# A change to a kernel

A Trainium2 kernel in Tile. Each change is traced through the code before it is run; then its result is given, and at the end why.

## The inputs

From the reference program:

~~~python
D_MODEL = 1024
BATCH = 1
SEQ = 1024
DEPTH = 1
N_META = 16
BLOCK = 128
PAD = BLOCK - N_META
WINDOW = 128
A_HEADS = 8
A_KV_HEADS = 2
A_HEAD_DIM = 64
B_HEADS = 8
B_HEAD_DIM = 64
B_Q_RANK = 256
B_KV_RANK = 128
IDX_HEADS = 4
IDX_DIM = 64
TOPK_MAX = 256
N_BUCKETS = 32
MAX_DISTANCE = 128
TOTAL_HEADS = A_HEADS + B_HEADS
D_FF = -(-8 * D_MODEL // (3 * 256)) * 256
EPS = 1e-6
NEG = -1e30
IN_WIDTHS = (A_HEADS * A_HEAD_DIM, A_KV_HEADS * A_HEAD_DIM, A_KV_HEADS * A_HEAD_DIM,
             B_Q_RANK, B_KV_RANK, IDX_HEADS * IDX_DIM, IDX_DIM, IDX_HEADS, 2 * D_MODEL)
IN_SPLITS = tuple(sum(IN_WIDTHS[:i + 1]) for i in range(len(IN_WIDTHS) - 1))
D_IN = sum(IN_WIDTHS)
kernel_name = "hybrid_gated_swa_sink_dsa_mla_block"
_drawn_inputs = setup_inputs
def setup_inputs(seed: int = 0) -> dict:
    key = jax.random.key(seed)
    ks = jax.random.split(key, 24)
    f32 = jnp.float32
    def dense(k, shape, fan_in):
        return jax.random.normal(k, shape, f32) * (fan_in ** -0.5)
    def gain(k, shape):
        return 1.0 + 0.05 * jax.random.normal(k, shape, f32)
    return {
        "x": jax.random.normal(ks[0], (BATCH, SEQ, D_MODEL), f32),
        "meta_tokens": jax.random.normal(ks[1], (N_META, D_MODEL), f32),
        "attn_norm_g": gain(ks[2], (DEPTH, D_MODEL)),
        "w_in": dense(ks[3], (DEPTH, D_MODEL, D_IN), D_MODEL),
        "b_gates": 0.02 * jax.random.normal(ks[4], (DEPTH, 2 * D_MODEL), f32),
        "q_norm_g": gain(ks[5], (DEPTH, B_Q_RANK)),
        "kv_norm_g": gain(ks[6], (DEPTH, B_KV_RANK)),
        "w_uq": dense(ks[7], (DEPTH, B_Q_RANK, B_HEADS * B_HEAD_DIM), B_Q_RANK),
        "w_uk": dense(ks[8], (DEPTH, B_KV_RANK, B_HEADS, B_HEAD_DIM), B_KV_RANK),
        "w_uv": dense(ks[9], (DEPTH, B_KV_RANK, B_HEADS, B_HEAD_DIM), B_KV_RANK),
        "idx_k_ln_g": gain(ks[10], (DEPTH, IDX_DIM)),
        "idx_k_ln_b": 0.02 * jax.random.normal(ks[11], (DEPTH, IDX_DIM), f32),
        "sinks": 0.5 * jax.random.normal(ks[12], (DEPTH, A_HEADS), f32),
        "rel_bias": 0.2 * jax.random.normal(ks[13], (N_BUCKETS, TOTAL_HEADS), f32),
        "w_branch_a": dense(ks[14], (DEPTH, A_HEADS * A_HEAD_DIM, D_MODEL), A_HEADS * A_HEAD_DIM),
        "w_branch_b": dense(ks[15], (DEPTH, B_HEADS * B_HEAD_DIM, D_MODEL), B_HEADS * B_HEAD_DIM),
        "w_out": dense(ks[16], (DEPTH, D_MODEL, D_MODEL), D_MODEL),
        "ffn_norm_g": gain(ks[17], (DEPTH, D_MODEL)),
        "w_ffn_gate": dense(ks[18], (DEPTH, D_MODEL, D_FF), D_MODEL),
        "w_ffn_up": dense(ks[19], (DEPTH, D_MODEL, D_FF), D_MODEL),
        "w_ffn_down": dense(ks[20], (DEPTH, D_FF, D_MODEL), D_FF),
        "final_norm_g": gain(ks[21], (D_MODEL,)),
    }
def setup_inputs(seed=0):
    import zlib
    import numpy as np
    out = dict(_drawn_inputs(seed))
    spreads = {}
    factors = {'attn_norm_g': 3.31,
     'b_gates': 8.0,
     'q_norm_g': 8.0,
     'kv_norm_g': 7.14,
     'idx_k_ln_g': 5.895,
     'idx_k_ln_b': 8.0,
     'sinks': 64.0,
     'rel_bias': 2.898,
     'ffn_norm_g': 6.502}
    for name, (base, spread) in spreads.items():
        noise = np.random.default_rng([zlib.crc32(name.encode()), seed]).standard_normal(out[name].shape)
        drawn = base * np.exp(spread * noise) if base else spread * noise
        out[name] = jnp.asarray(drawn.astype(out[name].dtype))
    for name, factor in factors.items():
        out[name] = (out[name] * factor).astype(out[name].dtype)
    return out
~~~

## The kernel

This version passes the check below. Parts that the changes do not touch are left out, as marked.

~~~python
from contextlib import ExitStack, nullcontext
import numpy as np
import concourse.bass as bass
from concourse import mybir
from concourse.masks import make_identity
F32 = mybir.dt.float32
F32R = mybir.dt.float32r
BF = mybir.dt.bfloat16
I32 = mybir.dt.int32
U16 = mybir.dt.uint16
I16 = mybir.dt.int16
AF = mybir.ActivationFunctionType
# ... lines 13 to 16 left out
P = 128
D = 1024
KC = D // P
T = 1024
NB = T // P
NM = 16
C = NM + T
# ... lines 24 to 28 left out
EPS = 1e-6
NBUCK = 32
NT = 383
UNIT = 1024
WOUT_AT = {1: ("11",), 3: ("12",), 5: ("22",), 7: ("21",)}
HALF1 = (4, 5, 6, 7, 0, 1, 2, 3)
WINOGRAD = {"m1": ("11", "11", None, ((0, 0, ALU.add),)), "m2": ("12", "21", None, ((0, 0, ALU.add),)),
            "m3": ("s4", "22", "m5", ((0, 1, ALU.add),)), "m4": ("22", "t4", None, ((1, 0, ALU.subtract),)),
            "m5": ("s1", "t1", None, ((1, 1, ALU.add),)), "m6": ("s2", "t2", "m1", ((0, 1, ALU.add),)),
            "m7": ("s3", "t3", "m6", ((1, 0, ALU.add), (1, 1, ALU.add)))}
# ... lines 39 to 55 left out
ACT_ROWS = ((7, 2), (5, 3))
ONP = (("p", 2), ("dp", 1), ("dp", 1), ("dp", 1), ("p", 2), ("p", 2), ("p", 2), ("p", 2))
WA = dict(tag="wa", unit=512, bufs=6)
# ... lines 59 to 61 left out
def width(j):
    return NM + P * (j + 1)
# ... lines 64 to 71 left out
    res, at = [], 0
# ... lines 73 to 76 left out
def block_kernel(tc, nc, I, out):
    es = ExitStack()
    with es:
        dr = es.enter_context(tc.tile_pool(name="dr", bufs=1, space=DRAM))
        const = es.enter_context(tc.tile_pool(name="const", bufs=1))
        Program(tc, nc, I, out, dr, const).run()
class Program:
    def __init__(self, tc, nc, I, out, dr, const):
        self.tc, self.nc, self.I, self.out, self.dr, self.const = tc, nc, I, out, dr, const
# ... lines 86 to 89 left out
        self.ps_es.close()
        for name, n in (("mm", mm), ("sp", sp), ("tp", tp), ("pv", pv), ("gp", gp)):
            if n:
                pool = self.ps_es.enter_context(self.tc.tile_pool(name=name, bufs=n, space=PSUM, reuse_waits="tile"))
                setattr(self, name, pool)
    def pool(self, name, bufs=1, side=None):
        return self.tc.tile_pool(name=name, bufs=bufs, side=side, reuse_waits="tile")
# ... lines 97 to 111 stand in the diff
        lv = lo.rearrange("p (m e) q -> p m e q", e=2)
        for e in range(2):
            own, other = slice(64 * e, 64 * e + 64), slice(64 - 64 * e, 128 - 64 * e)
            nc.scalar.activation(hv[own, :, e, :], ps[own], AF.Copy, scale=scale)
            nc.vector.scalar_tensor_tensor(lv[:64, :, e, :], ps[own], scale, hv[own, :, e, :].bitcast(F32),
                                           op0=ALU.mult, op1=ALU.subtract)
            nc.gpsimd.tensor_scalar(hv[other, :, e, :], hv[own, :, e, :].bitcast(F32), 1.0, 1.0, op0=ALU.mult, op1=ALU.mult)
# ... lines 119 to 123 left out
    def stack(self, ps, own, dst):
        nc = self.nc
        if own.start == 0:
            nc.scalar.copy(dst[:64], ps[own])
            nc.vector.tensor_sub(dst[64:], ps[own], dst[:64].bitcast(F32))
        else:
            nc.scalar.copy(dst[64:], ps[own])
            nc.gpsimd.tensor_scalar(dst[:64], dst[64:].bitcast(F32), 1.0, 1.0, op0=ALU.mult, op1=ALU.mult)
            nc.vector.tensor_sub(dst[64:], ps[own], dst[64:].bitcast(F32))
    def weights(self, pool, src, tag="w", unit=UNIT, raw_bufs=2, bufs=None, lo_dve=False, size=None, raw_pool=None):
        nc = self.nc
        tags = tag if isinstance(tag, tuple) else [f"{tag}_{nm}" for nm in ("hi", "lo", "raw")]
        srcs = src if isinstance(src, list) else [src]
        p, kc = srcs[0].shape[:2]
        n = sum(a.shape[2] for a in srcs)
        per = min(kc, max(1, unit // n))
        out = []
        for k0 in range(0, kc, per):
            kn = min(per, kc - k0)
            t = []
            for nm, dt, bf in zip(tags, (F32R, F32R, F32), (bufs, bufs, raw_bufs)):
                tl = (raw_pool if raw_pool and dt == F32 else pool).tile([p, size or unit], dt, name=nm, tag=nm, bufs=bf)
                t.append(tl[:, :kn * n].rearrange("p (k n) -> p k n", k=kn))
            at = 0
            for a in srcs:
                nc.sync.dma_start(t[2][:, :, at:at + a.shape[2]], a[:, k0:k0 + kn, :])
                at += a.shape[2]
            nc.scalar.copy(t[0], t[2])
            (nc.vector if lo_dve else nc.gpsimd).tensor_sub(t[1], t[2], t[0].bitcast(F32))
            out += [(t[0][:, k, :], t[1][:, k, :]) for k in range(kn)]
        return out
    def matmul(self, *args, **kw):
        mm = self.nc.tensor.matmul(*args, **kw)
        self.tensor_insts.append(mm.ins)
        return mm
    def transpose(self, *args):
        mm = self.nc.tensor.transpose(*args)
        self.tensor_insts.append(mm.ins)
        return mm
    def mm3(self, ps, terms, after=None, start=True, stop=True, **kw):
        n = len(terms)
        for i, (lh, ll, rh, rl) in enumerate(terms):
            for k, (a, b) in enumerate(((lh, rh), (lh, rl), (ll, rh))):
                first = next(after) if after else None
                with self.tc.issue_after(first) if first else nullcontext():
                    mm = self.matmul(ps, a, b, start=start and i + k == 0, stop=stop and i == n - 1 and k == 2, **kw)
        return mm.ins
    def rsqrt(self, pool, v, n, tag):
        nc = self.nc
        y = pool.tile([P, n], F32, name=f"{tag}_y", tag=f"{tag}_y", bufs=1)
        a = pool.tile([P, n], F32, name=f"{tag}_a", tag=f"{tag}_a", bufs=1)
        nc.gpsimd.tensor_tensor(y, v, self.power[:, :n], op=ALU.pow)
        nc.vector.tensor_mul(a, y, y)
        nc.vector.scalar_tensor_tensor(a, a, -0.5, v, op0=ALU.mult, op1=ALU.mult)
        nc.vector.scalar_tensor_tensor(y, a, 1.5, y, op0=ALU.add, op1=ALU.mult)
        return y
# ... lines 180 to 184 left out
    def setup(self, tmp):
        nc, I, const = self.nc, self.I, self.const
# ... lines 187 to 198 left out
        at = 0
# ... lines 200 to 209 left out
        pt = self.tp.tile([P, 512], F32, name="tp", tag="tp")
        nc.tensor.transpose(pt[:, :rows], raw, self.ident[:rows, :rows])
        nc.vector.tensor_copy(self.vec, pt[:, :rows])
# ... lines 213 to 218 left out
    def setup_late(self):
        nc = self.nc
        nc.vector.tensor_scalar(self.nsink, self.sink, -1.0, None, op0=ALU.mult)
        pt = self.tp.tile([P, 512], F32, name="tp", tag="tp")
        nc.tensor.transpose(pt[:, :2], self.ln, self.ident[:2, :2])
        nc.vector.tensor_copy(self.lnT, pt[:, :2])
    def bias_tables(self, tmp):
        nc, I = self.nc, self.I
# ... lines 227 to 242 left out
    def load_bias(self, dst, k, h=0):
        src = self.bias_dram[k][:, :, :]
        skew = bass.AP(tensor=src.tensor, offset=src.offset + 127 + NT * h, ap=[[8 * NT - 1, P], [NT, dst.shape[1]], [1, 256]])
        self.nc.sync.dma_start(dst, skew)
    def phase1(self):
        nc, I = self.nc, self.I
        self.wq_dram, self.bq_dram = [[[self.dr.tile([P, 512], F32, name=f"{nm}_dram{m}{h}") for h in range(2)] for m in range(4)]
# ... lines 250 to 264 left out
        self.wg = self.xh_es.enter_context(self.pool("wg", side="right"))
# ... lines 266 to 269 left out
        self.xt = [xtp.tile([P, KC, NM + 512], F32R, name=f"xt{i}") for i in range(2)]
# ... lines 271 to 274 left out
        at = [0, 0, 2 * sum(width(j) for j in (5, 4, 2, 1)), 0]
# ... lines 276 to 280 left out
        with self.pool("x") as xp, self.pool("setup") as tmp:
            self.load_x(xp)
            self.setup(tmp)
            self.norm_x(xp)
# ... lines 285 to 287 left out
        self.qnp = wa.enter_context(self.pool("qn"))
        self.wq0 = self.latent_weights()
        with self.pool("idx") as ip:
            self.indexer(ip)
        self.wp = wa.enter_context(self.pool("wa"))
        self.spread_bias()
        n1 = len(self.tensor_insts)
        search = self.select_topk(tk)
# ... lines 296 to 304 stand in the diff
        self.swa_es = ExitStack()
        self.window_setup(self.swa_es.enter_context(self.pool("swa")))
        for g in range(2):
            for b in range(NB):
                self.window_block(g, b, (self.pv, "pv"))
        self.swa_es.close()
        self.gates(0, n1, n2, len(self.tensor_insts))
        self.xt_es.close()
    def load_x(self, xp):
        nc, I = self.nc, self.I
        self.xtiles = {}
        for b in (0, 1, 2, 3, NB, 4, 5, 6, 7):
            n = NM if b == NB else P
            t = self.xtiles[b] = xp.tile([n, D], F32, name=f"x{b}")
# ... lines 319 to 323 left out
    def load_index_weights(self):
        nc, src = self.nc, self.win(1152, 324)
        for k in range(KC):
            raw = self.wg.tile([P, 512], F32, name="wa_raw", tag="wa_raw", bufs=2)[:, :324]
            nc.sync.dma_start(raw, src[:, k])
            hi, lo = self.wi[k]
            nc.scalar.copy(hi, raw)
            nc.gpsimd.tensor_sub(lo, raw, hi.bitcast(F32))
    def gate_weights(self, c):
        return self.weights(self.wg, self.win(1476 + P * c, P), raw_pool=self.wg, unit=512, bufs=WB)
    def norm_x(self, xp):
# ... lines 335 to 347 stand in the diff
                if i % 2 == 0:
                    nc.scalar.activation(junk[0][:n, :], tiles[b], AF.Square, accum_out=ss[:n, i:i + 1])
                else:
# ... lines 351 to 357 stand in the diff
                    nc.scalar.activation(tiles[b], tiles[b], AF.Copy, scale=r[:n, i:i + 1])
                else:
                    nc.vector.tensor_scalar(tiles[b], tiles[b], r[:n, i:i + 1], None, op0=ALU.mult)
            for k in range(KC):
                pool, tag = rings[k % len(rings)]
                pt = pool.tile([P, 512], F32, name=tag, tag=tag)
                for i in range(4):
                    nc.tensor.transpose(pt[:, P * i:P * i + P], tiles[4 * half + i][:, P * k:P * k + P], self.ident)
# ... lines 366 to 371 stand in the diff
                mv = xp.tile([P, KC, NM], F32, name="mv")
                nc.vector.tensor_mul(mv, pt[:, :P].rearrange("p (k t) -> p k t", k=KC),
                                     self.vec[:, gcol:gcol + KC].unsqueeze(2).to_broadcast([P, KC, NM]))
                self.split(mv, *[t[:, :, :NM] for t in self.xt])
    def tok(self, b):
        return slice(0, NM) if b == NB else slice(NM + P * b, NM + P * b + P)
    def x_parts(self, k, c):
        first = NM + 512
# ... lines 380 to 385 left out
    def win(self, lo, n):
        return self.I["w_in"][0][:, lo:lo + n].rearrange("(k p) n -> p k n", p=P)
    def indexer(self, ip):
        nc, I = self.nc, self.I
# ... lines 390 to 396 left out
        for b in [NB] + list(range(NB)):
            n = NM if b == NB else P
            ps = self.mm.tile([P, 512], F32, name="ps", tag="ps")
            lo = 68 if b == NB else 0
            self.mm3(ps[:n, lo:324], self.x_terms(b, w, slice(lo, 324)))
# ... lines 402 to 408 left out
            nc.scalar.copy(dup, ps[:, :256].rearrange("p (h d) -> p h d", h=4).unsqueeze(2).to_broadcast([P, 4, 2, 64]))
            pt = self.tp.tile([P, 512], F32, name="tp", tag="tp")
            for h in range(4):
                self.transpose(pt[:, P * h:P * h + P], dup[:, h].rearrange("p o d -> p (o d)"), self.ident)
            iqts[b] = [wk.tile([P, 4, P], F32R, name=f"{nm}{b}") for nm in ("iqh", "iql")]
            self.split(pt.rearrange("p (h q) -> p h q", h=4), *iqts[b])
        NBP = NB + 1
        mu = ip.tile([P, NBP], F32, name="mu")
        nc.vector.tensor_reduce(mu, ik, axis=AX.X, op=ALU.add)
# ... lines 418 to 422 left out
        nc.vector.tensor_reduce(var, sq, axis=AX.X, op=ALU.add)
        nc.vector.tensor_scalar(var, var, 1.0 / 64, EPS, op0=ALU.mult, op1=ALU.add)
        r = self.rsqrt(ip, var, NBP, "rk")
# ... lines 426 to 430 left out
        for bs in ([NB], [0, 1, 2, 3], [4, 5, 6, 7]):
            pt = self.tp.tile([P, 512], F32, name="tp", tag="tp")
            n = NM if bs[0] == NB else P
            for i, b in enumerate(bs):
                self.transpose(pt[:, n * i:n * i + n], ikd[:n, b].rearrange("p o d -> p (o d)"), self.ident[:n, :n])
            c = slice(self.tok(bs[0]).start, self.tok(bs[-1]).stop)
            nc.vector.tensor_scalar(val[:, c], pt[:, :n * len(bs)], self.lnT[:, 0:1], self.lnT[:, 1:2], op0=ALU.mult, op1=ALU.add)
            nc.scalar.copy(ikT[:, c], val[:, c])
# ... lines 439 to 442 left out
        for j in range(1, NB):
            W = width(j)
            iqt = iqts[j]
            for h in range(4):
# ... lines 447 to 456 left out
                if h == 0:
                    nc.vector.tensor_scalar(s, r[:, :W], wcol, 0.0, op0=ALU.mult, op1=ALU.add)
                else:
                    nc.vector.scalar_tensor_tensor(s, r[:, :W], wcol, s, op0=ALU.mult, op1=ALU.add)
# ... lines 461 to 471 left out
    def latent_weights(self):
        nc, src = self.nc, self.win(768, 256)
        parts = [self.qnp.tile([P, 2, T], F32R, name=f"wq{k}", tag=f"qn{k}", bufs=1).rearrange("p a (k n) -> p (a k) n", n=256)
                 for k in range(2)]
        for k in range(0, KC, 2):
            raw = self.wg.tile([P, 512], F32, name="wa_raw", tag="wa_raw", bufs=2).rearrange("p (k n) -> p k n", k=2)
            nc.sync.dma_start(raw, src[:, k:k + 2, :])
            hi, lo = [t[:, k:k + 2] for t in parts]
            nc.scalar.copy(hi, raw)
            nc.gpsimd.tensor_sub(lo, raw, hi.bitcast(F32))
        return [(parts[0][:, k], parts[1][:, k]) for k in range(KC)]
    def proj_tokens(self, lp):
        nc = self.nc
        NBP = NB + 1
        self.lraw = lp.tile([P, NBP, 384], F32, name="lraw")
        junk = lp.tile([P, 256], F32, name="junk")
        ss = lp.tile([P, 2 * NBP], F32, name="ssq")
        nc.vector.memset(ss, 1.0)
        for part in range(2):
            n0 = 256 if part == 0 else 128
            cols = [self.win(640, 128), self.win(1024, 128)]
            w = self.weights(self.wp, raw_pool=self.wg, src=cols, **WA) if part else self.wq0
            for b in list(range(NB)) + ([NB] if part else []):
                n = NM if b == NB else P
                ps = self.bank()
                self.mm3(ps[:n, :256], self.x_terms(b, w, slice(0, 256)))
                src = ps[:n, 256 - n0:256]
                nc.scalar.activation(junk[:n, :n0], src, AF.Square, accum_out=ss[:n, NBP * part + b:NBP * part + b + 1])
                nc.scalar.copy(self.lraw[:n, b, 256 * part:256 * part + n0], src)
                if part:
                    vraw = lp.tile([P, P], F32, name="vraw", tag="vraw", bufs=3)
                    nc.scalar.copy(vraw[:n], ps[:n, :P])
                    nc.sync.dma_start(self.wv_dram[:n, b], vraw[:n])
            half = ss[:, NBP * part:NBP * part + NBP]
            nc.vector.tensor_scalar(half, half, 1.0 / n0, EPS, op0=ALU.mult, op1=ALU.add)
        rlat = self.rsqrt(lp, ss, 2 * NBP, "rlat")
        for b in [NB] + list(range(NB)):
            n = NM if b == NB else P
            for part, cc in list(enumerate((slice(0, 256), slice(256, 384))))[b // NB:]:
                r = rlat[:n, part * NBP + b:part * NBP + b + 1]
                self.scaled = nc.vector.tensor_scalar(self.lraw[:n, b, cc], self.lraw[:n, b, cc], r, None, op0=ALU.mult).ins
    def latents(self, lp):
        nc, raw = self.nc, self.lraw
        self.ck = [lp.tile([P, C], F32R, name=f"ck{k}") for k in range(2)]
        self.qn = [self.qnp.tile([P, 2, T], F32R, name=f"qn{k}", tag=f"qn{k}", bufs=1) for k in range(2)]
        scales = [self.vec[:, self.col["q_norm_g"] + c:][:, :1] for c in range(2)] + [self.vec[:, self.col["kv_norm_g"]:][:, :1]]
        for bs in ([NB], [0, 1, 2, 3], [4, 5, 6, 7]):
            n = NM if bs[0] == NB else P
            c0 = 2 if n == NM else 0
            for c in range(c0, 3):
                pt = self.tp.tile([P, 512], F32, name="tp", tag="tp")
                for i, b in enumerate(bs):
# ... lines 524 to 530 stand in the diff
        return pool.tile([P, 512], F32, name=tag, tag=tag)
    def stored(self, lp, ps, dst, scale=None):
        n, m = ps.shape
        t = lp.tile([P, 512], F32, name="st", tag="st", bufs=4)[:n, :m]
        if scale is None:
            self.nc.scalar.copy(t, ps)
        else:
            self.nc.scalar.activation(t, ps, AF.Copy, scale=scale)
        self.nc.sync.dma_start(dst, t)
    def sparse_inputs(self, lp):
        I, ck, qn = self.I, self.ck, self.qn
        kw = dict(raw_pool=self.wg, **WA)
        wuq = self.weights(self.wp, I["w_uq"][0].rearrange("(k p) n -> p k n", p=P), **kw)
        wuk = self.weights(self.wp, I["w_uk"].rearrange("o c h d -> c o (h d)"), **kw)
        wuv = self.weights(self.wp, I["w_uv"].rearrange("o c h d -> c o (h d)"), **kw)
        for m in range(4):
            wc = slice(P * m, P * m + P)
            for h in range(2):
                ps = self.bank()
                c = slice(512 * h, 512 * h + 512)
                self.mm3(ps, [(wuq[k][0][:, wc], wuq[k][1][:, wc], qn[0][:, k, c], qn[1][:, k, c]) for k in range(2)])
                self.stored(lp, ps, self.bq_dram[m][h])
            at = 0
            for n in SPL:
                ps = self.bank()
                self.mm3(ps[:, :n], [(wuk[0][0][:, wc], wuk[0][1][:, wc], ck[0][:, at:at + n], ck[1][:, at:at + n])])
                self.stored(lp, ps[:, :n], self.bk_dram[m][:, at:at + n])
                at += n
        for b in range(NB + 1):
            n, c = NM if b == NB else P, self.tok(b)
            ps = self.bank()
            self.mm3(ps[:n], [(ck[0][:, c], ck[1][:, c], *wuv[0])])
            self.stored(lp, ps[:n], self.bv_dram[:n, b])
    def feature_cols(self, ps, w, wcols, lo, n, after=None):
# ... lines 565 to 570 stand in the diff
            ps = self.bank()
# ... lines 572 to 584 stand in the diff
    def window_setup(self, ap):
        nc = self.nc
        NBP = NB + 1
        self.ap = ap
        self.bt_a = ap.tile([P, 8, 256], F32, name="bt_a")
        self.load_bias(self.bt_a, 0)
        self.window_masks()
# ... lines 592 to 596 left out
        for n, bs in ((NM, slice(NB, NBP)), (P, slice(0, NB))):
            nc.sync.dma_start(raw[:n, bs].rearrange("p b h d -> p b (h d)"), self.wv_dram[:n, bs])
            nc.scalar.copy(va[:n, bs, :, 0, :], raw[:n, bs])
            nc.vector.tensor_sub(va[:n, bs, :, 1, :], raw[:n, bs], va[:n, bs, :, 0, :].bitcast(F32))
# ... lines 601 to 604 left out
    def stacked(self, pool, dst, src, bufs=1):
        nc = self.nc
        raw = pool.tile([P, (NB + 1) * P], F32, name="kraw", tag="kraw", bufs=bufs)[:, :C]
        self.doubled(raw, src)
        nc.scalar.copy(dst, raw)
        nc.vector.tensor_sub(dst[64:], raw[64:], dst[64:].bitcast(F32))
    def window_queries(self, g, u):
        nc, ap = self.nc, self.ap
        raw = ap.tile([P, 4, 256], F32, name="qraw", tag="qraw", bufs=1)
        for m in range(2):
            src = self.wq_dram[2 * g + m][u // 2][:, 256 * (u % 2):256 * (u % 2) + 256]
            self.doubled(raw[:, 2 * m:2 * m + 2], src.rearrange("(e d) q -> d e q", e=2))
        hi, lo = ap.tile([P, 4, 256], F32R, name="qhi", tag="qhi", bufs=2), self.qlo_a[u % 2]
        nc.scalar.copy(hi, raw)
        (nc.gpsimd if g + u else nc.vector).tensor_sub(lo[:64], raw[:64], hi[:64].bitcast(F32))
        return hi, lo
    def window_block(self, g, b, accp):
# ... lines 622 to 625 left out
        qc = slice(P * (b % 2), P * (b % 2) + P)
        W = 144 if b == 0 else 256
        k0 = NM + P * (b - 1) if b else 0
        pr = ap.tile([P, 4, 256], F32, name="pa", tag="pa", bufs=NPA)
        nm = ap.tile([P, 4], F32, name="nma", tag="nma", bufs=3)
        for hp in range(2):
            ps = self.sp.tile([P, 512], F32, name="s", tag="s")
            for e in range(2):
# ... lines 634 to 637 left out
                nc.vector.tensor_tensor_reduce(out=pr[:, h, :W], in0=s, in1=self.bt_a[:, 4 * g + h, 256 - W:], scale=-1.0,
                                               scalar=self.nsink[:, 4 * g + h:4 * g + h + 1], op0=ALU.add, op1=ALU.min,
                                               accum_out=nm[:, h:h + 1])
# ... lines 641 to 644 left out
        for h in range(4):
            nc.scalar.activation(pr[:, h, :W], pr[:, h, :W], AF.Exp, bias=nm[:, h:h + 1], scale=-1.0, accum_out=su[:, h:h + 1])
# ... lines 647 to 651 left out
        tiles = [(NB, 0, NM), (0, NM, P)] if b == 0 else [(b - 1, 0, P), (b, P, P)]
        for i, (blk, at, n) in enumerate(tiles):
            pt = self.tp.tile([P, 512], F32, name="tp", tag="tp")
            for h in range(4):
                self.transpose(pt[:n, P * h:P * h + P], pr[:, h, at:at + n], self.ident)
            t = [ap.tile([P, 512], F32R, name=nm_, tag=nm_, bufs=2) for nm_ in ("pth", "ptl")]
            if n == NM:
                for k in range(2):
                    self.clear(t[k])
            self.split(pt[:n], t[0][:n], t[1][:n])
# ... lines 662 to 667 left out
    def merge_heads(self, acc, o):
        nc = self.nc
        a = acc.rearrange("p (c e) q -> p c e q", e=2)
        for e in range(2):
            d = o[64 * e:64 * e + 64]
            nc.scalar.copy(d, a[64:, :, e, :])
            nc.vector.tensor_add(d, a[:64, :, e, :], d)
    def select_topk(self, ap):
# ... lines 676 to 678 left out
        self.causal(self.mask[0][:, NM:], P, 0, NEG)
# ... lines 680 to 682 left out
        self.lows = [None] + [h.bitcast(U16) for h in self.high[1:]]
        places = {j: i for i, j in enumerate((*DVE_ROWS, *[j for g in ACT_ROWS for j in g]))}
        col = lambda t, j: t[:, places[j]:places[j] + 1]
        nd = len(DVE_ROWS)
        searches = [self.search_act(ap, f"g{i}", g, thr[:, places[g[0]]:places[g[0]] + len(g)]) for i, g in enumerate(ACT_ROWS)]
        searches.append(self.search_dve(ap, DVE_ROWS, thr[:, :nd]))
        for _ in range(16):
# ... lines 690 to 697 stand in the diff
            nc.vector.tensor_scalar(self.mask[j], self.scores[j], col(thr, j), None, op0=ALU.is_gt, op1=ALU.add, accum_out=col(cnt, j))
        nc.vector.tensor_scalar(cnt, cnt, -1.0, float(TOPK), op0=ALU.mult, op1=ALU.add)
        for j in range(1, NB):
            W = width(j)
            s, t = self.scores[j], col(thr, j)
            eq = self.mask[j]
            rank = self.high[j].bitcast(I16)
            nc.vector.tensor_scalar(eq[:, :W], s, t, None, op0=ALU.is_equal)
            nc.vector.tensor_tensor_scan(rank[:, :W], eq[:, :W], eq[:, :W], 0.0, op0=ALU.add, op1=ALU.max)
            nc.vector.scalar_tensor_tensor(eq[:, :W], rank[:, :W], col(cnt, j), eq[:, :W], op0=ALU.is_le, op1=ALU.mult)
            nc.vector.scalar_tensor_tensor(eq[:, :W], s, t, eq[:, :W], op0=ALU.is_gt, op1=ALU.add)
            nc.vector.tensor_scalar(self.mask[j], eq[:, :W], -1.0, -NEG, op0=ALU.add, op1=ALU.mult)
            self.causal(self.mask[j][:, W - P:], P, 0, NEG)
    def low_halves(self, j, equal, sign, base):
        nc = self.nc
        half = self.mask[j].bitcast(U16)
        src = self.scores[j].bitcast(U16).rearrange("p (n e) -> p n e", e=2)[:, :, 0]
        nc.gpsimd.tensor_scalar(half, src, sign, base, op0=ALU.mult, op1=ALU.add)
        nc.vector.scalar_tensor_tensor(self.lows[j], *equal, half, op0=ALU.is_equal, op1=ALU.mult)
    def search_dve(self, ap, rows, thr):
# ... lines 718 to 721 left out
        def count(op, at, src, out=cnt):
            for i, j in enumerate(rows):
                nc.vector.tensor_scalar(self.mask[j], src[j], at[:, i:i + 1], None, op0=op, op1=ALU.add, accum_out=out[:, i:i + 1])
# ... lines 725 to 730 left out
        nc.vector.tensor_scalar(sign, base, -2.0 / 65535, 1.0, op0=ALU.mult, op1=ALU.add)
        count(ALU.is_gt, thr, self.high, need)
        nc.vector.tensor_scalar(need, need, -1.0, float(TOPK), op0=ALU.mult, op1=ALU.add)
        for i, j in enumerate(rows):
            c = slice(i, i + 1)
            self.low_halves(j, (self.high[j], thr[:, c]), sign[:, c], base[:, c])
        nc.vector.memset(low, 32768.0)
        for k in range(15, -1, -1):
            count(ALU.is_ge, low, self.lows)
            nc.vector.tensor_sub(cnt, cnt, need)
            nc.vector.tensor_scalar(cnt, cnt, 0.0, 0.5 if k else 1.0, op0=ALU.is_ge, op1=ALU.subtract)
            nc.vector.scalar_tensor_tensor(low, cnt, float(1 << k), low, op0=ALU.mult, op1=ALU.add)
# ... lines 743 to 746 left out
    def search_act(self, ap, tag, rows, thr):
# ... lines 748 to 758 left out
        def count(src, at, out, scale=1.0):
            for i, j in enumerate(rows):
                nc.scalar.activation(self.mask[j], src[j], AF.Sign, bias=at[:, i:i + 1], scale=scale, accum_out=out[:, i:i + 1])
        def bits(src):
            for k in range(15, -1, -1):
                count(src, b, acc, 2.0 ** -k)
                m = 2.0 if k else 1.0
                g.tensor_scalar(T1, b, m, 1.0, op0=ALU.mult, op1=ALU.add)
# ... lines 767 to 771 left out
        g.tensor_scalar(T0, b, -1.0, 0.5, op0=ALU.mult, op1=ALU.add)
        g.tensor_scalar(b, b, 1.0, -1.0, op0=ALU.mult, op1=ALU.add)
        count(keys, b, acc)
        g.tensor_scalar(base, T0, 0.0, 65535.0, op0=ALU.is_lt, op1=ALU.mult)
        g.tensor_scalar(sign, base, -2.0 / 65535, 1.0, op0=ALU.mult, op1=ALU.add)
        for i, j in enumerate(rows):
            g.tensor_scalar(bar[:, i:i + 1], acc[:, i:i + 1], -1.0, float(2 * TOPK - 2 * width(j)), op0=ALU.mult, op1=ALU.add)
        for i, j in enumerate(rows):
            o = slice(i, i + 1)
# ... lines 781 to 783 left out
        g.tensor_scalar(T1, b, -1.0, 0.5, op0=ALU.mult, op1=ALU.add)
# ... lines 785 to 787 left out
        nc.vector.tensor_scalar(h, T0, 1.0, 0.0, op0=ALU.mult, op1=ALU.add)
# ... lines 789 to 792 left out
    def gates(self, *cuts):
        behind, n, marks = list(self.tensor_insts), (32 - LATE) * KC * 3, [None] * GSP[0]
# ... lines 795 to 802 left out
    def gate(self, c, half, w, marks, both=False):
# ... lines 804 to 807 left out
        ps = pool.tile([P, 512], F32, name=tag, tag=tag)
        self.feature_cols(ps, w, slice(0, P), NM + 512 * half, 512, marks)
        t = self.wg.tile([P, 512], F32, name="gt", tag="gt", bufs=2)
        nc.scalar.activation(t, ps, AF.Tanh, scale=0.5, bias=self.vec[:, b0 + c:b0 + c + 1])
        nc.gpsimd.tensor_scalar(t, t, 0.5, 0.5, op0=ALU.mult, op1=ALU.add)
        nc.sync.dma_start(self.gate_dram[half][c], t)
    def phase_b(self):
        nc, I = self.nc, self.I
        self.psum(0, *BP, 1, 1)
        self.marks = []
        with self.pool("kv", side="right") as kvp, self.pool("slb", side="right") as wp:
            qlo = [wp.tile([P, 2, 256], F32R, name=f"qlo{k}") for k in range(2)]
            for t in qlo:
                self.clear_lo(t)
            first = self.queries(wp, 0, ORDER[0][0], qlo[0])
            pm = [wp.tile([P, 256], F32R, name=f"pm{k}") for k in range(4)]
            self.vm = [wp.tile([P, 2, P], F32R, name=f"vm{k}") for k in range(2)]
# ... lines 825 to 830 left out
            for pr in range(4):
                kb, vb = kv
                bt = wp.tile([P, 2, 256], F32, name="bt_b", tag="bt_b", bufs=2)
                self.load_bias(bt, 1, 2 * pr)
                for i, sb in enumerate(ORDER[pr]):
                    q = self.queries(wp, pr, sb, qlo[i % 2]) if pr + i else first
                    self.sparse_block(wp, pr, sb, q, kb, vb, pm, bt)
# ... lines 838 to 842 left out
            self.branch_b(0, self.wg, iter([self.marks[min(len(self.marks) - 1, int(len(self.marks) * a))] for a in at]))
        self.mask_es.close()
    def keys_values(self, kvp, pr):
# ... lines 846 to 851 left out
        wc = slice(P * pr, P * pr + P)
        nc.sync.dma_start(raw.rearrange("p b h d -> p b (h d)"), self.bv_dram[:, :NB, wc])
        nc.scalar.copy(vb[:, :, :, 0, :], raw)
        nc.vector.tensor_sub(vb[:, :, :, 1, :], raw, vb[:, :, :, 0, :].bitcast(F32))
        raw = kvp.tile([64, 64], F32, name="mraw", tag="mraw", bufs=1)
        for e in range(2):
            r = slice(32 * e, 32 * e + NM)
            nc.sync.dma_start(raw[r], self.bv_dram[:NM, NB, P * pr + 64 * e:P * pr + 64 * e + 64])
            v = self.vm[pr % 2][r, e]
            nc.scalar.copy(v[:, :64], raw[r])
            nc.gpsimd.tensor_sub(v[:, 64:], raw[r], v[:, :64].bitcast(F32))
        return kb, vb
    def queries(self, wp, pr, sb, lo):
        nc = self.nc
        raw = wp.tile([P, 2, 256], F32, name="qraw", tag="qraw", bufs=2)
        src = self.bq_dram[pr][sb // 2][:, 256 * (sb % 2):256 * (sb % 2) + 256]
        self.doubled(raw, src.rearrange("(e d) q -> d e q", e=2))
        hi = wp.tile([P, 2, 256], F32R, name="qhi", tag="qhi", bufs=2)
        nc.scalar.copy(hi, raw)
        nc.vector.tensor_sub(lo[:64], raw[:64], hi[:64].bitcast(F32))
        return hi, lo
    def sparse_block(self, wp, pr, sb, q, kb, vb, pm, bt):
        nc = self.nc
        pmq = wp.tile([P, 2, 64], F32, name="pmq", tag="pmq", bufs=2)
        nc.gpsimd.memset(pmq, 0.0)
        rs = wp.tile([P, 2, 2], F32, name="rs", tag="rs", bufs=3)
        prs = {}
        for e in range(2):
            for par in range(2):
                p = prs[par, e] = wp.tile([P, C], F32, name="pb", tag="pb", bufs=NPB)
                self.softmax_row(wp, 2 * sb + par, q, e, P * par, kb, bt, p,
                                 pmq[:, par, 32 * e:32 * e + NM], rs[:, par, e:e + 1])
        self.weighted_values(wp, pr, sb, prs, pmq, rs, vb, pm)
    def softmax_row(self, wp, j, q, h, qc, kb, bt, p, pmq, rs):
# ... lines 886 to 888 left out
        st = wp.tile([P, 4], F32, name="st", tag="st", bufs=6)
        near = wp.tile([P, 256], F32, name="near", tag="near", bufs=NEARB)
        nc.gpsimd.tensor_add(near[:, 256 - nw:], bt[:, h, 256 - nw:], self.mask[j][:, W - nw:])
        init = -LOW
        for at, n in pieces(W):
# ... lines 894 to 904 left out
    def weighted_values(self, bp2, pr, sb, prs, pmq, rs, vb, pm):
# ... lines 906 to 912 left out
        pt = self.tp.tile([P, 512], F32, name="tp", tag="tp")
# ... lines 914 to 919 left out
        for e in range(2):
            for r in range(0, 2 * sb + 2, 2):
                last = r == 2 * sb
                pt = self.tp.tile([P, 512], F32, name="tp", tag="tp")
# ... lines 924 to 944 left out
    def load_o(self, pool, src, raw_bufs, bufs=8, lo_pool=True, ring=None):
# ... lines 946 to 954 left out
    def out_weights(self, pool, nh, lo_dve=False):
        return self.weights(pool, self.I["w_out"][0][:, 512 * nh:512 * nh + 512].rearrange("(k p) n -> p k n", p=P), lo_dve=lo_dve)
    def branch_a(self):
        nc, I = self.nc, self.I
# ... lines 959 to 980 left out
    def branch_b(self, half, gp, marks=None):
        nc, I, pool = self.nc, self.I, self.wg
        o = self.load_o(pool, self.ob_dram[half], 2, lo_pool=False, ring=gp if half else self.xhp, bufs=4 if half else 8)
        banks = ((self.gp, "gps"), (self.tp, "tp"), (self.sp, "s"), (self.tp, "tp"), (self.sp, "s"))
        for at, m in enumerate(HALF1 if half else range(KC)):
# ... lines 986 to 991 left out
            bank, tag = banks[m % len(banks) if half else 0]
# ... lines 993 to 1003 left out
    def load_out_weights(self, at):
        for name in WOUT_AT.get(at, ()):
            i, j = int(name[0]) - 1, int(name[1]) - 1
            src = self.I["w_out"][0][512 * i:512 * i + 512, 512 * j:512 * j + 512].rearrange("(k p) n -> p k n", p=P)
            with self.tc.issue_after(self.mixed_in):
                self.nc.sync.dma_start(self.W[name], src)
    def phase_mix(self):
        nc, I = self.nc, self.I
# ... lines 1012 to 1016 left out
        self.fwp = self.f_es.enter_context(self.pool("fwp"))
        xp = mes.enter_context(self.pool("mixed"))
# ... lines 1019 to 1050 left out
    def winograd(self, a, b, kc, order, banks, done=None):
        nc = self.nc
        a, b, sums = dict(a), dict(b), {}
        def combine(d, name, dst, x, y, op):
            for k in range(kc):
                nc.vector.tensor_tensor(d[dst][:, k], d[x][:, k], d[y][:, k], op=op)
            d[name] = d[dst]
        sub, plus = ALU.subtract, ALU.add
        for at, name in enumerate(order):
# ... lines 1060 to 1071 left out
            ps4 = sums[name] = sums[old] if old else banks(name)
            ops = []
            rows = name == "m4" and done
            for k in range(kc):
                ops.append((self.parts(a[an][:, k], self.fwp, ("fhl",), 4, False), self.parts(b[bn][:, k], self.rp, ("th", "tl"), NTH, False)))
            for k, i in [(k, i) for i in range(4) for k in range(kc)] if rows else [(k, i) for k in range(kc) for i in range(4)]:
                c = slice(P * i, P * i + P)
# ... lines 1079 to 1082 left out
                for half, nh, op in to:
                    h = self.h1[:, 4 * half + i, 512 * nh:512 * nh + 512]
                    nc.vector.tensor_tensor(h, h, ps4[i], op=op)
                    if done and (name, half, nh) in (("m3", 0, 1), ("m2", 0, 0), ("m7", 1, 1), ("m4", 1, 0)):
                        done(4 * half + i, nh)
    def open_h1(self, hp):
        self.hp = hp
        self.h1 = hp.tile([P, NB, D], F32, name="h1")
        self.ss = hp.tile([P, NB, 2], F32, name="ss")
    def squares(self, b, nh):
        ss = self.ss[:, b, nh:nh + 1]
        junk = self.fwp.tile([P, 512], F32, name="sq", tag="fs", bufs=2)
        self.nc.scalar.activation(junk, self.h1[:, b, 512 * nh:512 * nh + 512], AF.Square, accum_out=ss)
    def row_scale(self, b):
        nc = self.nc
        t = self.hp.tile([P, 3], F32, name="rh", tag="rh", bufs=4)
        v, y, z = [t[:, k:k + 1] for k in range(3)]
        nc.vector.tensor_scalar(v, self.ss[:, b, :1], self.ss[:, b, 1:], D * EPS, op0=ALU.add, op1=ALU.add)
        nc.gpsimd.tensor_tensor(y, v, self.power[:, :1], op=ALU.pow)
        nc.vector.scalar_tensor_tensor(z, y, y, v, op0=ALU.mult, op1=ALU.mult)
        self.scaled_dve = nc.vector.scalar_tensor_tensor(y, z, -3.0, y, op0=ALU.add, op1=ALU.mult).ins
        return y
    def norm_scaled(self, b):
        nc = self.nc
        r = self.row_scale(b)
        x = self.xs[b] = self.hp.tile([P, D], F32, name="xs", tag="xs", bufs=2)
        self.scaled_act = nc.scalar.activation(x, self.h1[:, b, :], AF.Copy, scale=r).ins
    def norm_transposed(self, b):
        nc, x = self.nc, self.xs[b]
        gcol = self.col["ffn_norm_g"]
        for kh in range(2):
            pt = self.sp.tile([P, 512], F32, name="s", tag="s")
            for k in range(4):
                nc.tensor.transpose(pt[:, P * k:P * k + P], x[:, 512 * kh + P * k:512 * kh + P * k + P], self.ident)
            g = self.vec[:, gcol + 4 * kh:gcol + 4 * kh + 4]
            dst = self.B[f"{kh + 1}{b // 4 + 1}"]
            nc.vector.tensor_mul(dst[:, :, P * (b % 4):P * (b % 4) + P], pt.rearrange("p (k t) -> p k t", k=4),
                                 g.unsqueeze(2).to_broadcast([P, 4, P]))
    def phase_ffn(self):
        nc, I = self.nc, self.I
        es = ExitStack()
        tp = es.enter_context(self.pool("tok"))
        B = self.B
# ... lines 1126 to 1131 left out
        for at, n in CUTS:
# ... lines 1133 to 1151 left out
    def operand(self, name):
        nc, hi = self.nc, self.Bhi[name]
        if name not in self.Blo:
            raw = self.B[name]
            pool, tag = next(self.places)
            lo = self.Blo[name] = pool.tile([P, 4, 512], F32R, name=f"l{name}", tag=tag, bufs=1)
            for k in range(4):
                nc.scalar.copy(hi[:, k], raw[:, k])
                nc.vector.tensor_sub(lo[:, k], raw[:, k], hi[:, k].bitcast(F32))
        return hi, self.Blo[name]
    def parts(self, src, ring, tags, bufs, lo_pool):
# ... lines 1163 to 1167 left out
        self.split(src, hi, lo, lo_pool=lo_pool)
        return hi, lo
    def ffn_hidden(self, ap, q):
        nc, I, wp = self.nc, self.I, self.fwp
        raws = [{}, {}]
        for kh in range(2):
            for a, nm in zip(raws, ("w_ffn_gate", "w_ffn_up")):
                r = wp.tile([P, 4, 256], F32, name="fr", tag="fr", bufs=4)
                with self.tc.issue_after(self.mixed_in) if q == 0 else nullcontext():
# ... lines 1177 to 1179 left out
        def weight(a, name):
            if name == "s2":
                t = wp.tile([P, 2, 4, P], F32, name="fs", tag="fs", bufs=2)
# ... lines 1183 to 1191 left out
            t = wp.tile([P, 2, 4, P], F32R, name="fhl", tag="fhl", bufs=4)
            hi, lo = t[:, 0], t[:, 1]
            nc.scalar.copy(hi, a[name])
            (nc.gpsimd if q else nc.vector).tensor_sub(lo, a[name], hi.bitcast(F32))
            return hi, lo
        def product(wname, bname, banks=None):
            w = [weight(a, wname) for a in raws]
            first = banks is None
# ... lines 1200 to 1209 left out
        def copies(banks):
            out = [ap.tile([P, 512], F32, name="ft", tag="ft", bufs=8) for _ in range(2)]
            for k in range(2):
                nc.scalar.copy(out[k], banks[k])
# ... lines 1214 to 1245 left out
            nc.sync.dma_start(self.act_dram[nm][q], t)
    def ffn_down(self):
        nc, I, kc = self.nc, self.I, NF // 2
        wd, b = self.I["w_ffn_down"][0], {}
        groups = [(k, min(4, kc - k)) for k in range(0, kc, 4)]
        homes = {"11": ("h11", "h21", "b11"), "12": ("ht2", "b21", "ht1"), "22": ("bt2", "ht3", "bt1"), "21": ("h22", "b12", "ht4")}
        rings, turn = ("bt4", "spare"), 0
# ... lines 1253 to 1259 stand in the diff
            if fresh:
                b[fresh] = []
            last = name == "m4"
            ops = []
            pool, tag = (self.sp, "s") if name in ("m5", "m2") else (self.mm, "ps")
            ps4 = sums[name] = sums[old] if old else [pool.tile([P, 512], F32, name=tag, tag=tag) for _ in range(4)]
            for g, (k0, n) in enumerate(groups):
# ... lines 1267 to 1274 left out
                for i in range(n):
# ... lines 1276 to 1293 left out
                    else:
                        t = self.fwp.tile([P, 2, 512], F32R, name="fhl", tag="fhl", bufs=4)
                        u = self.ring.tile([P, 2, 512], F32R, name="yhl", tag="yhl", bufs=3)
                        op = t[:, 0], t[:, 1], u[:, 0], u[:, 1]
                    split(x, *op[:2])
                    split(y, *op[2:])
                    ops.append(op)
            if name == "m1":
                with self.tc.issue_after(dma.ins):
                    for t in range(NB):
                        nc.sync.dma_start(self.h1[:, t, :], self.h1_dram[t])
            if name == "m7":
                gain = self.fwp.tile([P, D], F32, name="gain", tag="fs", bufs=2)
                nc.sync.dma_start(gain, I["final_norm_g"].unsqueeze(0).to_broadcast([P, D]))
                nc.gpsimd.tensor_scalar(gain, gain, -16.0, 1.0, op0=ALU.mult, op1=ALU.mult)
            for k, i in [(k, i) for i in range(4) for k in range(kc)] if last else [(k, i) for k in range(kc) for i in range(4)]:
                c = slice(P * i, P * i + P)
                xh, xl, yh, yl = ops[k]
                self.mm3(ps4[i], [(xh[:, c], xl[:, c], yh, yl)], start=not old and k == 0, stop=k == kc - 1, skip_group_check=bool(old))
                if k < kc - 1:
                    continue
                for half, nh, op in to:
                    t = 4 * half + i
                    h = self.h1[:, t, 512 * nh:512 * nh + 512]
# ... lines 1318 to 1328 stand in the diff
            if mode[nh] == "p":
                nc.scalar.activation(y[:, c], self.h1[:, b, c], AF.Copy, scale=r)
                nc.gpsimd.tensor_mul(y[:, c], y[:, c], gain[:, c])
            else:
                nc.vector.scalar_tensor_tensor(y[:, c], self.h1[:, b, c], r, gain[:, c], op0=ALU.mult, op1=ALU.mult)
            nc.sync.dma_start(self.out[0, P * b:P * b + P, c], y[:, c])
_INS = ["x", "meta_tokens", "attn_norm_g", "w_in", "b_gates", "q_norm_g", "kv_norm_g", "w_uq", "w_uk", "w_uv",
        "idx_k_ln_g", "idx_k_ln_b", "sinks", "rel_bias", "w_branch_a", "w_branch_b", "w_out", "ffn_norm_g",
# ... lines 1337 to 1339 left out
    half = NBUCK // 2
# ... lines 1341 to 1346 left out
def kernel(**inputs):
# ... lines 1348 to 1353 left out
    I = {k: nc.dram_tensor(f"in_{k}", a.shape, mybir.dt.from_np(a.dtype), kind="ExternalInput").ap() for k, a in arrays.items()}
    out = nc.dram_tensor("out_y", (1, T, D), F32, kind="ExternalOutput").ap()
# ... lines 1356 to 1359 left out
~~~

## The check

Each version is built for the chip and then run in the instruction-level simulator with its race detector on. The run must end, and the outputs must be finite and agree with the reference within bounds. A version can fail by a data race, a semaphore race, a deadlock, NaN or inf, wrong values, a read of memory that it has not written, or a refusal by the build. The simulator fills memory that was never written with NaN and refuses most reads of bytes that still belong to an earlier tile. Tile gives a tile its slot at its first write; tiles of one tag take their slots in the order in which the code first writes them, while other ready work may be reordered; a deadlock over slots is found when the kernel is built.

## Change 1, to the kernel above

~~~diff
--- before.py
+++ after.py
@@ -97,15 +97,16 @@
     def split(self, ps, hi, lo, scale=None, lo_pool=False):
         nc = self.nc
         if scale is None:
-            nc.scalar.copy(hi, ps)
+            a = nc.scalar.copy(hi, ps)
         else:
-            nc.scalar.activation(hi, ps, AF.Copy, scale=scale)
+            a = nc.scalar.activation(hi, ps, AF.Copy, scale=scale)
         if lo_pool:
-            nc.gpsimd.tensor_sub(lo, ps, hi.bitcast(F32))
+            b = nc.gpsimd.tensor_sub(lo, ps, hi.bitcast(F32))
         elif scale is None:
-            nc.vector.tensor_sub(lo, ps, hi.bitcast(F32))
+            b = nc.vector.tensor_sub(lo, ps, hi.bitcast(F32))
         else:
-            nc.vector.scalar_tensor_tensor(lo, ps, scale, hi.bitcast(F32), op0=ALU.mult, op1=ALU.subtract)
+            b = nc.vector.scalar_tensor_tensor(lo, ps, scale, hi.bitcast(F32), op0=ALU.mult, op1=ALU.subtract)
+        return a.ins, b.ins
     def spread(self, ps, hi, lo, scale):
         nc = self.nc
         hv = hi.rearrange("p (m e) q -> p m e q", e=2)
@@ -296,9 +297,10 @@
         next(search)
         with self.pool("lt") as lp:
             self.proj_tokens(lp)
+            self.window_keys(lp)
+            self.latents(lp)
             next(search, None)
             self.window_inputs(lp)
-            self.latents(lp)
             self.sparse_inputs(lp)
         n2 = len(self.tensor_insts)
         self.wa_es.close()
@@ -335,13 +337,13 @@
         nc, I = self.nc, self.I
         gcol = self.col["attn_norm_g"]
         tiles = self.xtiles
-        st = [xp.tile([P, 5], F32, name=f"ss{h}") for h in range(2)]
+        st = [xp.tile([P, 4], F32, name=f"ss{h}") for h in range(2)]
         for h in range(2):
             nc.vector.memset(st[h], 1.0)
         rings = ((self.tp, "tp"), (self.sp, "s"), (self.mm, "ps"), (self.tp, "tp"), (self.sp, "s"), (self.mm, "ps"))
         junk = [xp.tile([P, D], F32, name=f"junk{i}") for i in range(2)]
         for half in range(2):
-            blocks = list(range(4 * half, 4 * half + 4)) + ([NB] if half == 0 else [])
+            blocks = list(range(4 * half, 4 * half + 4))
             ss = st[half]
             for i, b in enumerate(blocks):
                 n = tiles[b].shape[0]
@@ -351,7 +353,7 @@
                     nc.vector.tensor_tensor_reduce(out=junk[1][:n, :], in0=tiles[b], in1=tiles[b], scale=1.0, scalar=0.0,
                                                    op0=ALU.mult, op1=ALU.add, accum_out=ss[:n, i:i + 1])
             nc.vector.tensor_scalar(ss, ss, 1.0 / D, EPS, op0=ALU.mult, op1=ALU.add)
-            r = self.rsqrt(xp, ss, 5, f"rx{half}")
+            r = self.rsqrt(xp, ss, 4, f"rx{half}")
             for i, b in enumerate(blocks):
                 n = tiles[b].shape[0]
                 if i == 3:
@@ -366,6 +368,12 @@
                 cols = slice(NM + 512 * half, NM + 512 * half + 512)
                 self.split(pt, *self.x_parts(k, cols), scale=self.vec[:, gcol + k:gcol + k + 1])
             if half == 0:
+                m = tiles[NB]
+                sm = xp.tile([P, 1], F32, name="ssm")
+                nc.vector.memset(sm, 1.0)
+                nc.scalar.activation(junk[0][:NM, :], m, AF.Square, accum_out=sm[:NM])
+                nc.vector.tensor_scalar(sm, sm, 1.0 / D, EPS, op0=ALU.mult, op1=ALU.add)
+                nc.vector.tensor_scalar(m, m, self.rsqrt(xp, sm, 1, "rxm")[:NM], None, op0=ALU.mult)
                 pt = self.tp.tile([P, 512], F32, name="tp", tag="tp")
                 for k in range(KC):
                     nc.tensor.transpose(pt[:, NM * k:NM * k + NM], tiles[NB][:, P * k:P * k + P], self.ident[:NM, :NM])
@@ -524,7 +532,7 @@
                     self.transpose(pt[:, n * i:n * i + n], raw[:n, b, P * c:P * c + P], self.ident[:n, :n])
                 at = self.tok(bs[0]).start - (0 if c == 2 else NM)
                 dst = self.ck if c == 2 else [t[:, c] for t in self.qn]
-                self.split(pt[:, :n * len(bs)], *[t[:, at:at + n * len(bs)] for t in dst], scale=scales[c])
+                self.scaled_act, self.scaled = self.split(pt[:, :n * len(bs)], *[t[:, at:at + n * len(bs)] for t in dst], scale=scales[c])
     def bank(self):
         self.alt += 1
         pool, tag = ((self.mm, "ps"), (self.sp, "s"))[self.alt % 2]
@@ -565,6 +573,14 @@
         self.mm3(ps, [(w[k][0][:, wcols], w[k][1][:, wcols], *self.x_parts(k, slice(lo, lo + n)))
                       for k in range(KC)], after)
     def window_inputs(self, lp):
+        for g in range(2):
+            w = self.weights(self.wp, raw_pool=self.wg, src=self.win(256 * g, 256), **WA)
+            for h in range(2):
+                for m in range(2):
+                    ps = self.bank()
+                    self.feature_cols(ps, w, slice(P * m, P * m + P), NM + 512 * h, 512)
+                    self.stored(lp, ps, self.wq_dram[2 * g + m][h], 0.125)
+    def window_keys(self, lp):
         w = self.weights(self.wp, raw_pool=self.wg, src=self.win(512, 128), **WA)
         at = 0
         for n in (264, 264, 512):
@@ -572,13 +588,6 @@
             self.feature_cols(ps[:, :n], w, slice(0, P), at, n)
             self.stored(lp, ps[:, :n], self.wk_dram[:, at:at + n])
             at += n
-        for g in range(2):
-            w = self.weights(self.wp, raw_pool=self.wg, src=self.win(256 * g, 256), **WA)
-            for h in range(2):
-                for m in range(2):
-                    ps = self.bank()
-                    self.feature_cols(ps, w, slice(P * m, P * m + P), NM + 512 * h, 512)
-                    self.stored(lp, ps, self.wq_dram[2 * g + m][h], 0.125)
     def doubled(self, dst, src):
         for o in range(2):
             self.nc.sync.dma_start(dst[64 * o:64 * o + 64], src)
@@ -690,8 +699,9 @@
             for s in searches:
                 next(s)
         yield
-        with self.tc.issue_after(self.scaled):
-            next(searches[-1])
+        for s in searches:
+            with self.tc.issue_after(self.scaled if s is searches[-1] else self.scaled_act):
+                next(s)
         while searches:
             searches = [s for s in searches if next(s, None) is not None]
         for j in range(1, NB):
@@ -1253,7 +1263,7 @@
         def split(src, hi, lo):
             nc.scalar.copy(hi, src)
             nc.vector.tensor_sub(lo, src, hi.bitcast(F32))
-        sums, gain = {}, None
+        sums, gain, outs = {}, None, {}
         for name in ("m1", "m5", "m6", "m3", "m7", "m2", "m4"):
             an, bn, old, to = WINOGRAD[name]
             fresh = {"m1": "11", "m5": "12", "m6": "22", "m2": "21"}.get(name)
@@ -1318,11 +1328,21 @@
                     nc.vector.tensor_tensor(h, h, ps4[i], op=op)
                     if (name, half, nh) in (("m3", 0, 1), ("m2", 0, 0), ("m7", 1, 1), ("m4", 1, 0)):
                         self.squares(t, nh)
+                        if nh == 0 and t < NB - 1 or t == NB - 1 and nh == 1:
+                            outs[t] = self.fwp.tile([P, D], F32, name="y", tag="fr", bufs=4)
+                        if t == NB - 1 and nh == 1:
+                            nc.gpsimd.tensor_mul(outs[t][:, 512:], self.h1[:, t, 512:], gain[:, 512:])
                         if nh == 0:
-                            self.final(t, self.fwp.tile([P, D], F32, name="y", tag="fr", bufs=4), gain)
+                            self.final(t, outs[t], gain)
     def final(self, b, y, gain):
         nc = self.nc
         r = self.row_scale(b)
+        if b == NB - 1:
+            nc.vector.scalar_tensor_tensor(y[:, :512], self.h1[:, b, :512], r, gain[:, :512], op0=ALU.mult, op1=ALU.mult)
+            nc.scalar.activation(y[:, 512:], y[:, 512:], AF.Copy, scale=r)
+            for nh in range(2):
+                nc.sync.dma_start(self.out[0, P * b:P * b + P, 512 * nh:512 * nh + 512], y[:, 512 * nh:512 * nh + 512])
+            return
         mode, n = ONP[(b + 4) % 8]
         for nh in range(0, 2, n):
             c = slice(512 * nh, 512 * nh + 512 * n)
~~~

### Trace

**Step 1. The diff in order.**
- `split` now binds its ACT instruction and its DVE or Pool instruction and returns both; operands are unchanged.
- `phase1`: after `proj_tokens` come `window_keys`, `latents`, the second `next(search, None)`, `window_inputs`, `sparse_inputs`. This touches the `wa` rings, `st`, `qn{k}`, `ck`, the banks of `bank()` and `tp`.
- `norm_x`: statistics shrink from 5 to 4 columns. The meta block gets `ssm` [128,1], `rxm_y` and `rxm_a`, after the transposes of half 0.
- `latents` stores the last split's instructions in `self.scaled_act` and `self.scaled`.
- `window_inputs` is cut in two; `window_keys` takes the first half.
- `select_topk`: the 17th `next` runs for every search under `issue_after`.
- `ffn_down` and `final`: an `outs` dictionary; block 7 gets its tile of tag `fr` at the end of m7, is premultiplied by gain there, and ends in its own branch.

**Step 2. `split` and its two results.** In `latents` the call passes `scale=scales[c]` and leaves `lo_pool` False. So `a` is `nc.scalar.activation` and `b` is `nc.vector.scalar_tensor_tensor`. The tuple unpacks as (ACT, DVE), matching `self.scaled_act, self.scaled`. The last trip is bs = [4,5,6,7], c = 2, so both names hold the split of the last `ck` columns. The other printed callers drop the tuple.

**Step 3. Meta statistics.** Does any column go unread or unwritten? Blocks 0..3 give i = 0..3, columns 0..3 of a 4-wide tile that is memset to 1.0; `rsqrt(xp, ss, 4, ...)` matches. Half 1 holds blocks 4..7, the same.

For the meta block, `sm` is memset over 128 partitions, and `accum_out=sm[:NM]` overwrites 16. `tensor_scalar` then covers all 128, with finite values on the rest. `rsqrt(..., 1, "rxm")` uses `self.power[:, :1]`, a column the half-0 call has already read. Its result sliced `[:NM]` is [16,1], a legal pointer scalar for `m` of [16,1024]. `junk[0][:NM, :]` is rewritten after the half-0 squares; Tile orders that. The meta transposes are printed below the scaling and read `tiles[NB]` after it. Mean, EPS and factor are as before. The added space is three tiny tiles; the pool's total cannot be formed from the printed lines.

**Step 4. Moved projections.** Is any weight ring order broken? `window_keys`: n = 128, per = min(8, 4) = 4, so two `wa` tiles. Each `window_inputs` group: n = 256, per = 2, four tiles. The sequence of `wa` tiles is part 1's four, keys' two, then 4 + 4, then the sparse ones, the same as before, because `latents` takes none.

Keys' trips are at = 0, 264, 528 with n = 264, 264, 512, ending at 1040 = C. The boundary 528 = NM + 512 is where `x_parts` changes its part. `wk_dram` is written before `window_setup` in code order, and Tile tracks it.

**Step 5. `latents` earlier.** It reads `self.lraw`, whose last scaling stands at the end of `proj_tokens`. It writes `qn{k}` with bufs=1, the slot of `wq0`. The last readers of `wq0` are part 0's matmuls, all inside `proj_tokens`, so the slot can be released without anything later. Its PSUM comes from `tp` while `window_keys` uses `bank()`; `self.alt` moves through the same sequence. `ck` and `qn` are consumed by `sparse_inputs`, still later. The counts between n1 and n2 keep their total; only the order of `tensor_insts` inside changes, and `gates` is traced after all of them, so its edges still point backwards.

**Step 6. The search edges.** Could `issue_after` point forward or to an unset name? The first `next(search)` runs 16 rounds and stops at the bare `yield`. The second comes after `latents`, so both names are set. Generators from `search_act` get `self.scaled_act`, an ACT instruction; only their ACT instructions get the edge. The DVE search gets `self.scaled`. Both predecessors are earlier in the trace and need no result of the search's second part, so no cycle forms.

Could the 17th `next(s)` raise StopIteration for an ACT search? Its `bits` loops over 16 values of k, and printed code follows with `count(keys, b, acc)`, the base and more arithmetic. The yields themselves are in lines left out. The earlier version advanced these searches in the `while` loop, and the code after `bits` points to a second pass like the DVE one's 16 trips. This cannot be closed entirely from the printed lines. Data in the searches are separate rows, so interleaving changes no value.

**Step 7. Block 7's output tile: values.** m7 adds to (1,0) and (1,1). For i = 3, t = 7, the (1,1) add satisfies the `squares` condition. Target (1,1) gets m5 and m7 only, and m5 precedes m7, so `h1[:, 7, 512:]` is final there. `gain` is loaded and multiplied by -16 before m7's matmuls in code order. At m3 `gain` is None, but t is 0..3 with nh = 1, so neither new branch fires. At m2, nh = 0 and t = 0..3 make `outs[0..3]`; at m4, t = 4..6 make theirs, and t = 7 finds the one from m7.

In `final`, half 0 is h·r·gain on DVE; half 1 is (h·gain) times r on ACT, in place. Before, `ONP[3]` was ("dp", 1): the same two factors in another order. Every operand is SBUF fp32, so the Pool multiplication is legal. Both halves are written before their DMAs read them.

**Step 8. Block 7's output tile: slots.** Tag `fr` has 4 slots. First writes go `outs[7]`, 0, 1, 2, then 3. If slots were handed out strictly in rotation, `outs[3]` would need `outs[7]`'s slot. That tile is freed by `final(7)`, which needs `rh` number 7, also in a ring of 4. Numbers 3 to 6 of `rh` would be held by finals stuck behind `outs[3]`: a deadlock.

Does rotation apply? The `fs` tag has bufs=2 and holds `gain` from m7 to `final(7)`. Meanwhile `squares` takes a `sq` tile of `fs` for each of t = 4..7 at m7, for each of t = 0..3 at m2 and for each of t = 4..7 at m4. Under rotation the second `sq` would wait for `gain`, whose last reader needs those very squares. The starting kernel passes with this, so a free slot is taken, whichever it is. `outs[3]` then takes the slot of the first of 0..2 whose DMA ended.

Three slots circulate and each `final` needs one. The lines 1267-1293 of `ffn_down`, which may use `fr` for loads, are left out.

**Step 9. Weighing.** No fault is found in values, shapes, operands or order. The riskiest new access is the long-lived `outs[7]` in tag `fr`; it is closed by the way `gain` already sits in `tag="fs", bufs=2` beside the squares. The remaining doubt is the unseen yields of `search_act`, unseen users of `fr`, and the few added bytes in `x`. The forecast is that the version will pass; if it fails, a build deadlock over `fr` is the likeliest form.

Verdict before the run: it passes the check (chance of passing: 84 in 100).

### Result

The version passed the check. It also gave the right result on a Trainium2 chip.

## Why change 1 passed

A near version deadlocked:

~~~text
DeadlockException: Deadlock detected!
Tile y_14258 (needed by I-14264, InstActivation from kernel.py::1350) is waiting for a slot of tag 'fr' of pool 'fwp' (bufs=4); all of that tag's slots are held by y_14005, y_14014, y_14023, y_14032.
Tile rh_14433 (needed by I-14434, InstTensorScalarPtr from kernel.py::1110) is waiting for a slot of tag 'rh' (without tag= or offset=, a tile's tag is its name) of pool 'h2' (bufs=4); all of that tag's slots are held by rh_14259, rh_14274, rh_14289, rh_14304.
If the tiles on a line above must be live at the same time, raise bufs= for their tag or give some of them another tag.
[cut]
~~~

From that version to this one:

~~~diff
--- before.py
+++ after.py
@@ -1329,7 +1329,7 @@
                     if (name, half, nh) in (("m3", 0, 1), ("m2", 0, 0), ("m7", 1, 1), ("m4", 1, 0)):
                         self.squares(t, nh)
-                        if nh == half:
+                        if nh == 0 and t < NB - 1 or t == NB - 1 and nh == 1:
                             outs[t] = self.fwp.tile([P, D], F32, name="y", tag="fr", bufs=4)
-                        if nh == 1 and half == 1:
+                        if t == NB - 1 and nh == 1:
                             nc.gpsimd.tensor_mul(outs[t][:, 512:], self.h1[:, t, 512:], gain[:, 512:])
                         if nh == 0:
@@ -1338,5 +1338,5 @@
         nc = self.nc
         r = self.row_scale(b)
-        if b >= NB // 2:
+        if b == NB - 1:
             nc.vector.scalar_tensor_tensor(y[:, :512], self.h1[:, b, :512], r, gain[:, :512], op0=ALU.mult, op1=ALU.mult)
             nc.scalar.activation(y[:, 512:], y[:, 512:], AF.Copy, scale=r)
~~~

The easiest place to break is `outs[7]`, which takes a slot of tag `fr` (`bufs=4`) at m7 and keeps it until `final(7)` at m4. The line that keeps it right is `if nh == 0 and t < NB - 1 or t == NB - 1 and nh == 1:`: only block 7 takes its tile early, so three slots remain for blocks 0 to 6, each taken inside its own `final`.

The near version had `if nh == half:`. In half 1 that fired at m7 for t = 4, 5, 6 and 7, so four `y` tiles filled `fr`, likely `y_14005`, `y_14014`, `y_14023`, `y_14032`. At m2 block 0's `y_14258` found no slot. The finals of blocks 0 to 3 had taken the four `rh` tiles `rh_14259` to `rh_14304`, and could not free them without a `y`. The finals that would release `fr` begin with `rh_14433`, which waits for one of those four. That closes the cycle.

The deciding rule is in the message: a tile waits while all slots of its tag are held. The counts come from the code. Whether two or three early tiles would also build is not run.

The trace in hindsight. The forecast was right. Step 8 decided it: it counted one long-lived `outs[7]`, three circulating slots and the second ring `rh` of four, the same two rings the near version's message names. Step 6 rested on the unseen yields of `search_act`, and step 8 on unseen users of `fr`; step 3 could not form the total of pool `x`. The pass settles these three for this version. Step 8's reading that any free slot is taken was inferred from `gain` in tag `fs`; the pass agrees with it, while the near message, with all four slots held, does not test it.

To carry over. When a change takes a tile at an earlier step than the one that frees it, count how many tiles of that tag are held across the gap against `bufs`, and follow the freeing instruction into any other ring it needs, here `rh` with four slots.
